# A change to a kernel

A Trainium2 kernel in raw Bass. Each change is traced through the code before it is run; then its result is given, and at the end why.

## The inputs

From the reference program:

~~~python
D_MODEL = 1024
BATCH = 1
SEQ = 256
DEPTH = 2
GRID_W = 64
CTX_LEN = 256
ROPE_BASE = 10000.0
NORM_EPS = 1e-6
LB_FLOOR = 1e-30
Q_BLOCK = 128
CHUNK = 64
GLA_HEADS = 4
GLA_DK = 32
GLA_DV = 64
GLA_GATE_RANK = 16
GLA_GATE_NORM = 16.0
HG_HEADS = 4
HG_DIM = 64
MLA_HEADS = 4
MLA_Q_RANK = 192
MLA_KV_RANK = 128
MLA_NOPE = 64
MLA_ROPE = 32
MLA_DV = 64
DIFF_HEADS = 4
DIFF_DQK = 32
DIFF_DV = 64
PEER_HEADS = 8
PEER_NKEYS = 128
PEER_N_EXPERTS = PEER_NKEYS * PEER_NKEYS
PEER_DQ = 256
PEER_TOPK = 16
TOKEN_BLOCK = 128
GLA_COLS = (GLA_HEADS * GLA_DK, GLA_HEADS * GLA_DK, GLA_HEADS * GLA_DV, GLA_HEADS * GLA_DV, GLA_GATE_RANK, GLA_GATE_RANK)
HG_COLS = (HG_HEADS * HG_DIM,) * 5
MLA_COLS = (MLA_Q_RANK, MLA_KV_RANK, MLA_ROPE)
DIFF_COLS = (DIFF_HEADS * 2 * DIFF_DQK, DIFF_HEADS * 2 * DIFF_DQK, DIFF_HEADS * DIFF_DV)
MIXER_COLS = (sum(GLA_COLS), sum(HG_COLS), sum(MLA_COLS), sum(DIFF_COLS))
IN_COLS = sum(MIXER_COLS)
~~~

The reference program's inputs, by name, type and shape:

~~~text
x: float32 [1, 256, 1024]
c: float32 [1, 1024]
ctx: float32 [1, 256, 1024]
c_ctx: float32 [1024]
ada_w: float32 [2, 1024, 6144]
ada_b: float32 [2, 6144]
norm_mix_g: float32 [2, 1024]
norm_ffn_g: float32 [2, 1024]
w_in: float32 [2, 1024, 3200]
w_out: float32 [2, 1024, 1024]
gla_gate_w: float32 [2, 2, 16, 128]
gla_gate_b: float32 [2, 2, 128]
gla_norm_g: float32 [2, 64]
hgrn_lb_raw: float32 [2, 256]
hgrn_norm_g: float32 [2, 64]
mla_q_norm_g: float32 [2, 192]
mla_kv_norm_g: float32 [2, 128]
mla_w_uq: float32 [2, 192, 384]
mla_w_ukv: float32 [2, 128, 512]
diff_lambda: float32 [2, 4, 32]
diff_norm_g: float32 [2, 64]
peer_wq: float32 [2, 1024, 2048]
peer_keys: float32 [2, 8, 2, 128, 128]
peer_u: float32 [2, 16384, 1024]
peer_v: float32 [2, 16384, 1024]
final_norm_g: float32 [1024]
~~~

## The kernel

This version passes the check below. Parts that the changes do not touch are left out, as marked.

~~~python
from contextlib import ExitStack
import itertools
import math
import numpy as np
import concourse.bass as bass
from concourse import mybir
F32 = mybir.dt.float32
F32R = mybir.dt.float32r
U32 = mybir.dt.uint32
BF16 = mybir.dt.bfloat16
I32 = mybir.dt.int32
ALU = mybir.AluOpType
ACT = mybir.ActivationFunctionType
AX = mybir.AxisListType.X
P = 128
# ... lines 16 to 21 left out
T = CTX + SEQ
TT = T // P
# ... lines 24 to 26 left out
GLA_DK = 32
# ... lines 28 to 33 left out
MLA_DQ = MLA_NOPE + MLA_ROPE
DIFF_DQK = 32
GATE0 = 0
HQ = 4
GQ, GK = 6, 7
# ... lines 39 to 45 left out
LEVELS = [64, 32, 16, 8, 4, 2, 1]
NL = len(LEVELS)
HALF = P // 2
UNITS = [((0, 0), (0, 1)), ((0, 2), (0, 3)), ((0, 4), (0, 5)), ((0, 6), (1, 6)),
         ((1, 0), (1, 1)), ((1, 2), (1, 3)), ((1, 4), (1, 5)), None]
NU = len(UNITS)
# ... lines 52 to 54 left out
NKEY = 128
TOPK = 16
# ... lines 57 to 59 left out
NEG = -3.0e38
# ... lines 61 to 64 left out
        self.sem, self.n = sem, 0
# ... lines 66 to 77 left out
def bc(ap, axis, n):
    ap = ap.unsqueeze(axis)
    shape = list(ap.shape)
    shape[axis] = n
    return ap.to_broadcast(shape)
def halves(ap, L, side):
    return ap.rearrange("p a (n two l) -> p a n two l", two=2, l=L)[:, :, :, side, :]
def mids(ap, L):
    ap = halves(ap, L, 1)[:, :, :, 0:1]
    return ap.to_broadcast([P, ap.shape[1], HALF // L, L])
def build(nc, d, out):
    ctx = ExitStack()
    layer_sems = []
    def sem(name):
        layer_sems.append(nc.alloc_semaphore(name=name))
        return layer_sems[-1]
# ... lines 94 to 97 left out
    def sb(st, name, shape, dt=F32, side=None):
        return st.enter_context(nc.sbuf_tensor(name, shape, dt, side=side))
    with ctx:
        ps = ctx.enter_context(nc.psum_tensor("ps", [P, 8, BANK], F32))
# ... lines 102 to 110 left out
        mask = sb(ctx, "mask", [P, 2 * NL, HALF], I32)
        maskd = sb(ctx, "maskd", [P, P], I32)
# ... lines 113 to 119 left out
        dve_chain = Chain(ctx.enter_context(nc.semaphore("dve_chain")))
        ada_slab_in = [ctx.enter_context(nc.semaphore(f"ada_slab_in{r}")) for r in range(2)]
        ada_bias_in, ada_zeroed, ada_row_mm, ada_row_ev, ada_col_mm, ada_added = (
            ctx.enter_context(nc.semaphore(f"ada_{x}")) for x in ("bias_in", "zeroed", "row_mm", "row_ev", "col_mm", "added"))
        ada_before = [0, 0, 0]
        class AdaPart:
# ... lines 126 to 150 left out
            def clear(self, dve):
                for r in range(1 if self.single else 2):
                    zeroed = nc.vector.memset(ps[:, self.banks[r], :], 0.0)
# ... lines 154 to 176 left out
            def evac(self, act, i):
                act.wait_ge(ada_row_mm, self.chunks0 + i + 1)
                if i >= 2:
                    act.wait_ge(ada_col_mm, self.chunks0 + i - 1)
                nc.scalar.activation(self.row[:, i % 2, :], ps[:, self.banks[i % 2], :], ACT.Copy).then_inc(ada_row_ev, 1)
            def add_bias(self, dve):
                dve.wait_ge(ada_bias_in, 16 * (self.part + 1))
                dve.wait_ge(ada_col_mm, self.chunks0 + self.n)
                got = ps[:, self.banks[2], 0:8 * self.n].rearrange("p (n v) -> p n v", v=2)
# ... lines 186 to 261 left out
        class FfnNorm:
# ... lines 263 to 297 left out
            def turn(self, pe, k):
# ... lines 299 to 318 left out
        def phase_proj(l, lo, hp, fm, tm, hk, cum, mix, summed):
# ... lines 320 to 329 left out
            g_in, sq_done, sum_done, root_done, scaled, full_hi, full_lo0, full_lo1, shifted = (
# ... lines 331 to 335 left out
            with ExitStack() as st:
# ... lines 337 to 362 left out
                with nc.Block() as block:
                    @block.sync
                    def _(sp):
                        if not summed:
                            sp.dma_start(gain[:], d["norm_mix_g"][l]).then_inc(g_in, 16)
                        for p, c in enumerate(order):
# ... lines 369 to 372 left out
                            if p == RW - 1 and summed:
                                for dst, src in const:
                                    sp.dma_start(dst[:], src).then_inc(consts_in, 16)
# ... lines 376 to 386 left out
                    def _(pe):
# ... lines 388 to 392 left out
                        for p, c in enumerate(order):
# ... lines 394 to 397 left out
                            for k in range(DC):
                                if p == 0:
                                    if k in POOL_K:
                                        pe.wait_ge(full_lo0, POOL_K.index(k) + 1)
# ... lines 402 to 406 left out
                            if p == Z_AT:
                                pe.wait_ge(loaded, 48)
                                pe.wait_ge(ev_done, order.index(CQ1) + 1)
# ... lines 410 to 426 left out
                    def _(act):
                        def evac(p):
                            act.wait_ge(mm_done, p + 1)
                            c = order[p]
                            x = own[c]
                            nc.scalar.activation(fm[:, c, x:T], ps[:, p % 4, 0:T - x], ACT.Silu if c < SILU_CHUNKS else ACT.Copy,
                                                 scale=GLA_DK ** -0.5 if c == GQ else 1.0).then_inc(ev_done, 1)
                        def high(p):
# ... lines 435 to 437 left out
                            nc.scalar.activation(wh[:, p % WB], slab[:, p % RW], ACT.Copy).then_inc(hi_done, 1)
# ... lines 439 to 447 left out
                        for k in range(DC):
                            act.wait_ge(scaled, k + 1)
# ... lines 450 to 452 left out
                        for p in range(FM):
# ... lines 454 to 457 left out
                            if p == GATE_AT + 2:
                                act.wait_ge(e_ready, 1)
                                nc.scalar.activation(lbe[:], lbe[:], ACT.Exp).then_inc(e_done, 1)
                                act.wait_ge(e_ready, 2)
                                nc.scalar.activation(e, e, ACT.Exp).then_inc(e_done, 1)
                            if p == GATE_AT + 4:
                                act.wait_ge(e_ready, 3)
                                nc.scalar.activation(ea, ea, ACT.Exp).then_inc(e_done, 1)
                                act.wait_ge(e_done, 3)
                                nc.scalar.activation(ea, ea, ACT.Ln, bias=onecol[:], scale=1.0).then_inc(l_done, 1)
                        evac(FM - 2)
                        evac(FM - 1)
                        for k in range(DC):
# ... lines 471 to 473 left out
                            nc.scalar.activation(th[:, k % 2], tslab[:, k % 2], ACT.Copy).then_inc(thi_done, 1)
# ... lines 475 to 487 left out
                    def _(dve):
                        def step(ins):
                            dve_chain(dve, ins)
                        def gates():
                            dve.wait_ge(loaded, 48)
                            step(nc.vector.tensor_tensor(lbs[:, 0], lbr[:, 0], lbr[:, 1], ALU.max))
                            nc.vector.tensor_tensor(lbe[:], lbr[:], bc(lbs[:, 0], 1, DEPTH), ALU.subtract).then_inc(e_ready, 1)
# ... lines 495 to 567 left out
                        step(nc.vector.tensor_tensor(amp[:], amp[:], bc(gain[:], 2, 2), ALU.mult))
# ... lines 569 to 574 left out
                        for k in range(DC):
# ... lines 576 to 578 left out
                            last.then_inc(scaled, 1)
# ... lines 580 to 597 left out
                        for n in range(NT):
                            dve.wait_ge(tend, n + 1)
                            cols = slice((n % 2) * TMC // 2, (n % 2 + 1) * TMC // 2)
                            nc.vector.tensor_copy(tm[:, n // 2, cols], ps[:, n, 0:TMC // 2])
        def phase_scan(l, lo, fm, tm, hk, cum, mix):
            t0 = lo // P
            nt = TT - t0
            xj = range(1 if t0 else 0, 2)
# ... lines 606 to 613 stand in the diff
            EN = 2 * (NU + 2)
            UNITS_OF = (4, 7)
            with ExitStack() as st:
                exq = sb(st, f"scan_exq{l}", [P, 2, 2, NL, TT * HALF])
                exk = sb(st, f"scan_exk{l}", [P, 2, NL, TT * HALF])
                lk = sb(st, f"scan_lk{l}", [P, 2, NL, TT, P])
                xq = sb(st, f"scan_xq{l}", [P, 2, 4, P])
                xk = sb(st, f"scan_xk{l}", [P, 2, 4, P])
                ksum = mix[:, 3, :]
# ... lines 623 to 628 stand in the diff
                    return fm[:, GK, :] if c == 0 else hk[:, 2 * dr + c - 1, :]
                def queries(c):
                    return fm[:, GQ if c == 0 else HQ + c - 1, :]
                def tiles(ap, L):
# ... lines 633 to 652 stand in the diff
                            last = eng.tensor_tensor(qa, mid, halves(before, L, 0), ALU.subtract)
                    return last
                def key_arguments(eng, c, dr):
                    cb = cum[:, 3 * dr + c, t0:TT]
                    before, upto = cb[:, :, 0:P], cb[:, :, 1:P + 1]
                    for i, L in enumerate(LEVELS):
                        mid, ka = mids(before, L), tiles(key_factors(c, dr, i), L)
                        if dr == 0:
                            last = eng.tensor_tensor(ka, mid, halves(upto, L, 0), ALU.subtract)
                        else:
                            last = eng.tensor_tensor(ka, halves(before, L, 1), mid, ALU.subtract)
                    return last
# ... lines 665 to 686 stand in the diff
                            nc.vector.tensor_tensor(tot2[:, j], cum[:, :, 2 * j, P], cum[:, :, 2 * j + 1, P], ALU.add)\
                                .then_inc(tot_done, 1)
                        def level_keys(c, dr):
                            k = keys(c, dr).rearrange("p (a t) -> p a t", a=TT)
                            if c:
                                dve.wait_ge(unit_mm, EN * (first[c] - 1) + 2 * (UNITS_OF[dr]))
# ... lines 693 to 699 stand in the diff
                            last.then_inc(ready, 1)
                        def joining_keys(c):
                            q = queries(c).rearrange("p (a t) -> p a t", a=TT)
                            for dr in range(2):
                                k = keys(c, dr).rearrange("p (a t) -> p a t", a=TT)
                                dve.wait_ge(xexp_done, 2 * c + dr + 1)
                                for j in xj:
                                    a, b = XQ_TILES[dr][j], XK_TILES[dr][j]
                                    nc.vector.tensor_tensor(xq[:, dr, j], xq[:, dr, j], q[:, a], ALU.mult)
                                    nc.vector.tensor_tensor(xk[:, dr, j], xk[:, dr, j], k[:, b], ALU.mult)
# ... lines 710 to 745 stand in the diff
                            query_arguments(nc.vector, 0, dr)
                            key_arguments(nc.vector, 0, dr).then_inc(arg_done, 1)
                        for dr in range(2):
                            level_keys(0, dr)
                        for pr in range(4):
# ... lines 751 to 770 stand in the diff
                            for dr in range(2):
                                s = 3 * dr + c
                                cb = cum[:, s]
                                tot = [cum[:, s, t, P:P + 1] for t in range(TT)]
                                tot01, tot23 = tot2[:, 0, s:s + 1], tot2[:, 1, s:s + 1]
                                if c == 0 and dr == 0:
                                    act.wait_ge(tot_done, 2)
                                if dr == 0:
                                    o = 1
                                    jobs = [(xq, 0, 1, 1.0, None), (xq, 1, 3, 1.0, None), (xq, 2, 2, 1.0, None), (xq, 3, 3, 1.0, tot[2]),
                                            (xk, 0, 0, -1.0, tot[0]), (xk, 1, 2, -1.0, tot[2]),
                                            (xk, 2, 0, -1.0, tot01), (xk, 3, 1, -1.0, tot[1])]
                                else:
                                    o = 0
                                    jobs = [(xq, 0, 0, -1.0, tot[0]), (xq, 1, 2, -1.0, tot[2]),
                                            (xq, 2, 2, -1.0, tot23), (xq, 3, 3, -1.0, tot[3]),
                                            (xk, 0, 1, 1.0, None), (xk, 1, 3, 1.0, None),
                                            (xk, 2, 0, 1.0, None), (xk, 3, 1, 1.0, tot[0])]
                                for buf, j, t, scale, bias in jobs:
                                    if j < 2 and j not in xj:
                                        continue
                                    src = cb[:, t, o:o + P]
                                    if bias is None:
                                        last = nc.scalar.activation(buf[:, dr, j], src, ACT.Exp, scale=scale)
                                    else:
                                        last = nc.scalar.activation(buf[:, dr, j], src, ACT.Exp, scale=scale, bias=bias)
                                last.then_inc(xexp_done, 1)
                        def evac(pr):
                            if pr >= 2:
                                act.wait_ge(o_mm, pr - 1)
                            for part in range(2):
                                for m in range(2):
                                    n = EN * pr + 2 * (NU + part) + m
                                    dst = joined((2 * pr + m) % 4, part)
                                    act.wait_ge(unit_mm, n + 1)
                                    if t0 and part == 0:
                                        two = ps[:, n % RB, :].rearrange("p (dr j t) -> p dr j t", dr=2, j=2)[:, :, 1, :]
                                        nc.scalar.activation(dst.rearrange("p (dr j t) -> p dr j t", dr=2, j=2)[:, :, 1, :],
                                                             two, ACT.Copy).then_inc(x_ev, 1)
                                    else:
                                        nc.scalar.activation(dst, ps[:, n % RB, :], ACT.Copy).then_inc(x_ev, 1)
# ... lines 812 to 830 stand in the diff
                        def bank_free(n):
                            if n < RB:
                                return
                            pr, e = (n - RB) // EN, (n - RB) % EN
                            if e < 2 * NU:
                                pe.wait_ge(unit_ev, 2 * NU * pr + e + 1)
                            else:
                                pe.wait_ge(x_ev, 4 * pr + e - 2 * NU + 1)
                        def scores(pr):
                            c = heads[2 * pr][0]
                            q = queries(c)
                            rows = [slice(p0, p0 + w) for _, p0, w in heads[2 * pr:2 * pr + 2]]
                            for u, unit in enumerate(UNITS):
                                n = EN * pr + 2 * u
                                bank_free(n)
                                bank_free(n + 1)
# ... lines 847 to 853 stand in the diff
                                        for m, r in enumerate(rows):
                                            mm = nc.tensor.matmul(ps[:, (n + m) % RB, t * P:(t + 1) * P], ksum[r, t * P:(t + 1) * P],
                                                                  q[r, t * P:(t + 1) * P], start=True, stop=True)
# ... lines 857 to 868 stand in the diff
                            bank_free(n)
                            bank_free(n + 1)
                            for dr in range(2):
                                for j in xj:
                                    o = (2 * dr + j) * P
                                    for m, r in enumerate(rows):
                                        mm = nc.tensor.matmul(ps[:, (n + m) % RB, o:o + P], xk[r, dr, j, :], xq[r, dr, j, :],
                                                              start=True, stop=True)
                                        if dr == 1 and j == 1:
                                            mm.then_inc(unit_mm, 1)
# ... lines 879 to 881 left out
                            for s in range(2):
                                for dr in range(2):
                                    for m, r in enumerate(rows):
                                        mm = nc.tensor.matmul(ps[:, (n + m) % RB, s * 256:(s + 1) * 256], xk[r, dr, 2 + s, :],
                                                              xq[r, dr, 2:4, :], start=(dr == 0), stop=(dr == 1))
                                        if s == 1 and dr == 1:
                                            mm.then_inc(unit_mm, 1)
                        def output(pr):
                            pe.wait_ge(unit_ev, 2 * NU * (pr + 1))
                            pe.wait_ge(x_ev, 4 * (pr + 1))
                            if pr >= 2:
                                pe.wait_ge(o_ev, pr - 1)
                            for t in range(t0, TT):
                                parts = [(t, None, 0)]
                                for dr in range(2):
                                    for j in range(2):
                                        if XQ_TILES[dr][j] == t:
                                            parts.append((XK_TILES[dr][j], 0, (2 * dr + j) * P))
                                if t >= 2:
                                    for s in range(2):
                                        parts.append((s, 1, s * 256 + (t - 2) * P))
                                for j, (s, part, o) in enumerate(parts):
                                    for m in range(2):
                                        h = 2 * pr + m
                                        sco = sc[:, h % 4, t, :] if part is None else joined(h % 4, part)[:, o:o + P]
                                        mm = nc.tensor.matmul(ps[64 * m:64 * m + 64, 6 + pr % 2, t * P:(t + 1) * P],
                                                              tm[:, s, h * DV:(h + 1) * DV], sco,
                                                              start=(j == 0), stop=(j == len(parts) - 1))
# ... lines 910 to 917 stand in the diff
            def __init__(self, st, l, fm):
                self.l = l
                self.w_in = [sem(f"out_w_in{l}_{r}") for r in range(self.RW)]
                self.hi_done, self.lo_done = (sem(f"out_{x}{l}") for x in ("hi", "lo"))
# ... lines 922 to 926 left out
            def high(self, act, c):
                act.wait_ge(self.w_in[c % self.RW], 16 * (c // self.RW + 1))
                nc.scalar.activation(self.wh[:, c % 2], self.slab[:, c % self.RW], ACT.Copy).then_inc(self.hi_done, 1)
# ... lines 930 to 933 left out
        def phase_attn(l, lo, fm, tm, mix, ada_part, ow):
            t0 = lo // P
            nt = TT - t0
            lam_init = 0.8 - 0.6 * math.exp(-0.3 * l)
            (loaded, sq_done, sum_done, n_done, qk_mm, qk_ev, rot_mm, rot_ev, prep_done, lam_e, lam_x, s_done, nm_done, exp_done,
             diag_done, t_done, ptc_done, pv_done, oev_done, root_done) = (
                sem(f"attn_{x}{l}") for x in ("loaded", "sq_done", "sum_done", "n_done", "qk_mm", "qk_ev", "rot_mm", "rot_ev",
                                              "prep_done", "lam_e", "lam_x", "s_done", "nm_done", "exp_done", "diag_done", "t_done",
# ... lines 942 to 948 left out
            ND = HEADS * nt
            ncomp = [2 if n < ND else 1 for n in range(NUN)]
            keys_of = [T if t0 + n % nt >= CTX // P else CTX for n in range(NUN)]
# ... lines 952 to 968 left out
            before = {items[i]: items[i - 1] for i in range(1, len(items))}
# ... lines 970 to 976 left out
            with ExitStack() as st:
# ... lines 978 to 1003 left out
                heads = sb(st, f"post_heads{l}", [P, 6, 12])
# ... lines 1005 to 1013 left out
                with nc.Block() as block:
                    @block.sync
                    def _(sp):
# ... lines 1017 to 1023 left out
                        sp.dma_start(heads[:], d["heads"]).then_inc(heads_in, 16)
# ... lines 1025 to 1036 left out
                    def _(act):
# ... lines 1038 to 1049 left out
                        nc.scalar.activation(lame[:], lame[:], ACT.Exp).then_inc(lam_x, 1)
                        def item(x):
# ... lines 1052 to 1058 left out
                            if x in INV_HIGH_AT:
# ... lines 1060 to 1066 left out
                                nc.scalar.activation(rs_hi[:, lo:], (drs if j else hrs)[:, lo:], ACT.Copy).then_inc(inv_hi, 1)
# ... lines 1068 to 1073 left out
                            if n < HEADS:
                                nc.scalar.activation(qh[0:MLA_DQ, n, lo:], ps[0:MLA_DQ, 7, lo:], ACT.Copy).then_inc(qk_ev, 1)
                            elif n < 2 * HEADS:
                                nc.scalar.activation(kh[0:64, n - HEADS], ps[0:64, 7, :], ACT.Copy).then_inc(qk_ev, 1)
                            else:
                                nc.scalar.activation(vm[:, n - 2 * HEADS], ps[:, 7, 0:HEADS * DV], ACT.Copy).then_inc(qk_ev, 1)
                        def exps(n):
                            for c in range(ncomp[n]):
                                j = c0[n] + c
                                act.wait_ge(nm_done, j + 1)
                                if n >= 2:
                                    act.wait_ge(t_done, n - 1)
                                ns = keys_of[n]
                                scale = (DIFF_DQK if n < ND else MLA_DQ) ** -0.5
                                nc.scalar.activation(pr[:, n % 2, c, 0:ns], ps[:, 2 * (n % 2) + c, 0:ns], ACT.Exp, scale=scale,
                                                     bias=nm[:, j:j + 1], accum_out=rsum[:, j:j + 1]).then_inc(exp_done, 1)
                        def turned(n):
# ... lines 1091 to 1094 left out
                            nc.scalar.activation(pt[:, n % 2, 0:ns], ps[:, 4 + n % 2, 0:ns], ACT.Copy).then_inc(ptc_done, 1)
                        def evac(h):
                            act.wait_ge(pv_done, nt * (h + 1))
                            p0 = 64 * (h % 2)
                            nc.scalar.activation(mix[p0:p0 + 64, 4 + (h + HEADS) % (2 * HEADS) // 2, lo:], ps[p0:p0 + 64, 6, lo:],
                                                 ACT.Copy).then_inc(oev_done, 1)
# ... lines 1101 to 1115 left out
                    def _(pe):
                        def turn_pairs(n, bank):
                            rows, x = rots[n]
                            nc.tensor.matmul(ps[rows, bank, 0:SEQ], rotp[rows, rows], x, start=True, stop=True).then_inc(rot_mm, 1)
# ... lines 1120 to 1135 left out
                        def item(x):
# ... lines 1137 to 1139 left out
                            if it in before:
                                pe.wait_ge(*evacuated(before[it]))
# ... lines 1142 to 1172 left out
                        def scores(n):
# ... lines 1174 to 1180 left out
                            for c in range(ncomp[n]):
                                if n >= 2:
                                    pe.wait_ge(exp_done, c0[n - 1])
# ... lines 1184 to 1190 left out
                        def turn(n):
# ... lines 1192 to 1199 left out
                        def values(n):
# ... lines 1201 to 1206 left out
                            p0 = 64 * (h % 2)
# ... lines 1208 to 1231 left out
                    def _(dve):
# ... lines 1233 to 1291 left out
                        def maxima(n):
                            ns = keys_of[n]
                            scale = (DIFF_DQK if n < ND else MLA_DQ) ** -0.5
# ... lines 1295 to 1334 left out
        def add_gated(l, k, which, src, lo, hi=T):
# ... lines 1336 to 1343 left out
        def phase_out(l, lo, mix, ow, norm, q):
            ready = [0, 1, 2, 3, 6, 7, 4, 5]
# ... lines 1346 to 1426 left out
        def phase_route(l, lo, hp, hT, norm, q, ada_part, sparse, eid, gate, iT=None, jT=None, gT=None):
# ... lines 1428 to 1443 left out
            with ExitStack() as st:
# ... lines 1445 to 1472 left out
                with nc.Block() as block:
# ... lines 1474 to 1590 left out
                    def _(dve):
                        def step(ins):
                            dve_chain(dve, ins)
                        def top16(vals, ids, src, tmp):
                            tiles = range(nt)
# ... lines 1596 to 1687 left out
        def phase_stream(l, lo, hp, hT, norm, q):
# ... lines 1689 to 1692 left out
            NS = PH * TOPK
# ... lines 1694 to 1707 left out
            with ExitStack() as st:
# ... lines 1709 to 1740 left out
                with nc.Block() as block:
# ... lines 1742 to 1823 left out
                    def _(act):
# ... lines 1825 to 1846 left out
                        def exps(j):
                            act.wait_ge(top_done, j + 1)
                            nc.scalar.activation(best[:, j], best[:, j], ACT.Exp, bias=nbest[:, j:j + 1],
                                                 accum_out=esum[:, j:j + 1]).then_inc(x_done, 1)
# ... lines 1851 to 1913 left out
                    def _(dve):
# ... lines 1915 to 1917 left out
                        def route(j):
                            t, h = j // PH, j % PH
                            two = range(2)
                            score = [s_sb[:, 2 * h + k, t] for k in two]
                            first, rest = best[:, j, 0:8], best[:, j, 8:16]
                            flat, cut = cand[:].rearrange("p a b -> p (a b)"), s2[:].rearrange("p a k -> p (a k)")
                            dve.wait_ge(s_ev, 2 * h + 2)
                            got = [after(nc.vector.max(top[:, k, 0:8], score[k])) for k in two]
# ... lines 1926 to 1929 left out
                            got = [after(nc.vector.match_replace(s2[:, k], top[:, k, 0:8], score[k], NEG)) for k in two]
# ... lines 1931 to 1935 left out
                            for k in two:
                                wait(got[k])
                                done = after(nc.vector.max_index(idx[:, k, 8:16], top[:, k, 8:16], s2[:, k]))
# ... lines 1939 to 1943 left out
                            done = after(nc.vector.max(first, flat))
# ... lines 1945 to 1947 left out
                            done = after(nc.vector.match_replace(cut, first, flat, NEG))
                            yield
                            wait(done)
                            done = after(nc.vector.max(rest, cut))
                            yield
                            wait(done)
                            done = after(nc.vector.max_index(sel[:, 8:16], rest, cut))
# ... lines 1955 to 1958 left out
                            done = after(nc.vector.tensor_scalar(sela[:, 1], sel[:], 15, None, ALU.bitwise_and))
                            yield
                            wait(done)
                            done = after(nc.vector.tensor_copy(self_[:], sela[:].rearrange("p j k -> p (j k)")))
                            yield
                            wait(done)
                            done = after(nc.vector.tensor_tensor(eq[:], bc(self_[:], 2, TOPK), bc(iota[:, 0:TOPK], 1, 2 * TOPK), ALU.is_equal))
# ... lines 1966 to 1968 left out
                            done = after(nc.vector.tensor_tensor(e4, e4, bc(idf[:], 2, TOPK), ALU.mult))
                            yield
                            wait(done)
                            done = after(nc.vector.tensor_reduce(ij[:].rearrange("p j k -> p (j k)"), eq[:], AX, ALU.add))
# ... lines 1973 to 2035 left out
        def phase_experts(l, lo, hp, lent, hT, eid, gate, iT, jT, gT):
# ... lines 2037 to 2043 left out
            NS = PH * TOPK
# ... lines 2045 to 2067 left out
            with ExitStack() as st:
# ... lines 2069 to 2086 left out
                with nc.Block() as block:
# ... lines 2088 to 2173 left out
                    def _(act):
# ... lines 2175 to 2182 left out
                        def table(u):
# ... lines 2184 to 2191 left out
                            got = ps[:, 4 * (u % 2):4 * (u % 2) + 4, :].rearrange("p b (t i) -> p i (b t)", i=NKEY)
                            nc.scalar.activation(stage[:, b % 2, :, o:o + U], got, ACT.Copy).then_inc(g_ev, 1)
                        def weight(s):
# ... lines 2195 to 2197 left out
                            nc.scalar.activation(dots[:, s:s + 1], dots[:, s:s + 1], ACT.Copy,
                                                 scale=gate[:, s // NS, s % NS:s % NS + 1]).then_inc(swt_done, 1)
# ... lines 2200 to 2333 left out
def constants():
# ... lines 2335 to 2353 left out
    heads = np.zeros((P, 6, 12), np.float32)
# ... lines 2355 to 2360 left out
    mask = np.zeros((P, 2 * NL, HALF), np.int32)
    s = np.arange(P)[:, None]
    for dr in range(2):
        for i, L in enumerate(LEVELS):
# ... lines 2365 to 2419 left out
~~~

## The check

Each version is built for the chip and then run in the instruction-level simulator with its race detector on. The run must end, and the outputs must be finite and agree with the reference within bounds. A version can fail by a data race, a semaphore race, a deadlock, NaN or inf, wrong values, a read of memory that it has not written, or a refusal by the build. The simulator fills memory that was never written with NaN and refuses most reads of bytes that still belong to an earlier tile.

## Change 1, to the kernel above

~~~diff
--- before.py
+++ after.py
@@ -606,8 +606,8 @@
             arg_done, exp_done, xexp_done, ready, unit_mm, unit_ev, x_ev, o_mm, o_ev = (
                 sem(f"scan_{x}{l}") for x in ("arg_done", "exp_done", "xexp_done", "ready", "unit_mm", "unit_ev",
                                               "x_ev", "o_mm", "o_ev"))
-            zeroed, tot_done, pool_arg, pool_key, x_ready = (
-                sem(f"scan_{x}{l}") for x in ("zeroed", "tot_done", "pool_arg", "pool_key", "x_ready"))
+            zeroed, tot_done, pool_arg, x_ready, q_scaled, q_masked, even_copied = (
+                sem(f"scan_{x}{l}") for x in ("zeroed", "tot_done", "pool_arg", "x_ready", "q_scaled", "q_masked", "even_copied"))
             heads = [(0, GLA_DK * h, GLA_DK) for h in range(4)] + [(1 + h // 2, 64 * (h % 2), 64) for h in range(4)]
             first = [0, 2, 3, 4]
             RB = 6
@@ -623,6 +623,7 @@
                 tot2 = sb(st, f"scan_tot2{l}", [P, 2, 6])
                 sc = sb(st, f"scan_sc{l}", [P, 4, TT, P])
                 scx = sb(st, f"scan_scx{l}", [P, 2, 2, BANK])
+                turn = sb(st, f"scan_turn{l}", [P, 2])
                 def joined(h, part):
                     return scx[:, h, part] if h % 4 < 2 else mix[:, 4 + 2 * (h % 2) + part, :]
                 def keys(c, dr):
@@ -633,20 +634,22 @@
                     return ap[:, t0 * HALF:].rearrange("p (a n l) -> p a n l", a=nt, l=L)
                 key_room = [x.rearrange("p a t -> p (a t)").rearrange("p (i n) -> p i n", n=TT * HALF)
                             for x in (fm[:, HZ:HZ + 4, :], mix[:, 0:3, :])]
+                def query_factors(c, dr):
+                    return exk[:, dr] if c == 1 else exq[:, 0, dr]
                 def key_factors(c, dr, i):
                     if c != 1:
-                        return exk[:, dr, i]
+                        return (exq[:, 1, dr] if c else exk[:, dr])[:, i]
                     x = NL * dr + i
                     return key_room[0][:, x] if x < 8 else key_room[1][:, x - 8]
                 def key_ranges(c, dr):
                     if c != 1:
-                        return [exk[:, dr]]
+                        return [exq[:, 1, dr] if c else exk[:, dr]]
                     return [key_room[0][:, 7:8], key_room[1]] if dr else [key_room[0][:, 0:NL]]
                 def query_arguments(eng, c, dr):
                     cb = cum[:, 3 * dr + c, t0:TT]
                     before, upto = cb[:, :, 0:P], cb[:, :, 1:P + 1]
                     for i, L in enumerate(LEVELS):
-                        mid, qa = mids(before, L), tiles(exq[:, c % 2, dr, i], L)
+                        mid, qa = mids(before, L), tiles(query_factors(c, dr)[:, i], L)
                         if dr == 0:
                             last = eng.tensor_tensor(qa, halves(upto, L, 1), mid, ALU.subtract)
                         else:
@@ -665,22 +668,25 @@
                 def scale_queries(eng, c, dr):
                     q = queries(c).rearrange("p (a t) -> p a t", a=TT)
                     for i, L in enumerate(LEVELS):
-                        qa = tiles(exq[:, c % 2, dr, i], L)
+                        qa = tiles(query_factors(c, dr)[:, i], L)
                         last = eng.tensor_tensor(qa, qa, halves(q[:, t0:], L, 1 - dr), ALU.mult)
                     return last
                 with nc.Block() as block:
                     @block.gpsimd
                     def _(pool):
+                        for m in range(2):
+                            for p0 in range(0, P, 32):
+                                nc.gpsimd.memset(turn[p0:p0 + 32, m:m + 1], 1.0 if p0 // 32 % 2 == m else 0.0)
                         nc.gpsimd.memset(lk[:], 0.0).then_inc(zeroed, 1)
-                        pool.wait_ge(ready, 2)
+                        pool.wait_ge(x_ready, 1)
                         for dr in range(2):
                             query_arguments(nc.gpsimd, 1, dr)
                             key_arguments(nc.gpsimd, 1, dr).then_inc(pool_arg, 1)
-                        for dr in range(2):
-                            key_arguments(nc.gpsimd, 2, dr).then_inc(pool_key, 1)
+                        pool.wait_ge(ready, 4)
                         for dr in range(2):
                             pool.wait_ge(unit_mm, EN * (first[1] - 1) + 2 * UNITS_OF[dr])
-                            query_arguments(nc.gpsimd, 2, dr).then_inc(pool_arg, 1)
+                            query_arguments(nc.gpsimd, 2, dr)
+                            key_arguments(nc.gpsimd, 2, dr).then_inc(pool_arg, 1)
                     @block.vector
                     def _(dve):
                         for j in range(2):
@@ -693,7 +699,9 @@
                             else:
                                 dve.wait_ge(zeroed, 1)
                             dve.wait_ge(exp_done, 2 * c + dr + 1)
-                            scale_queries(nc.vector, c, dr)
+                            scaled = scale_queries(nc.vector, c, dr)
+                            if c == 0:
+                                scaled.then_inc(q_scaled, 1)
                             for i, L in enumerate(LEVELS):
                                 last = nc.vector.tensor_tensor(halves(lk[:, dr, i, t0:], L, dr), tiles(key_factors(c, dr, i), L),
                                                                halves(k[:, t0:], L, dr), ALU.mult)
@@ -710,36 +718,56 @@
                                 nc.vector.tensor_tensor(xq[:, dr, 2:4], xq[:, dr, 2:4], q[:, 2:4], ALU.mult)
                                 nc.vector.tensor_tensor(xk[:, dr, 2:4], xk[:, dr, 2:4], k[:, 0:2], ALU.mult)
                             nc.vector.tensor_tensor(ksum[:, lo:], keys(c, 0)[:, lo:], keys(c, 1)[:, lo:], ALU.add).then_inc(x_ready, 1)
+                        def copy_level(pr, u, j, m):
+                            dr, i = UNITS[u][j]
+                            L = LEVELS[i]
+                            h = 2 * pr + m
+                            bank = (EN * pr + 2 * u + (j if pr < first[1] else m)) % RB
+                            if pr < first[1]:
+                                got = ps[:, bank].rearrange("p (a m t) -> p a m t", a=TT, m=2)[:, t0:, m, :]
+                                got = got.rearrange("p a (n l) -> p a n l", l=L)
+                            else:
+                                got = ps[:, bank, j * 256 + t0 * HALF:(j + 1) * 256].rearrange("p (a n l) -> p a n l", a=nt, l=L)
+                            msk = bc(mask[:, NL * dr + i].rearrange("p (n l) -> p n l", l=L), 1, nt)
+                            return nc.vector.copy_predicated(halves(sc[:, h % 4, t0:], L, 1 - dr), msk, got)
+                        def gather_joint(pr, u):
+                            for j in range(2):
+                                n = 2 * u + j
+                                dve.wait_ge(unit_mm, EN * pr + n + 1)
+                                if 2 * NU * pr + n:
+                                    dve.wait_ge(even_copied, 2 * (NU - 1) * pr + n)
+                                copy_level(pr, u, j, 0).then_inc(even_copied, 1)
+                                if 2 * NU * pr + n:
+                                    dve.wait_ge(unit_ev, 2 * NU * pr + n)
+                                copy_level(pr, u, j, 1).then_inc(unit_ev, 1)
+                        def gather_apart(pr, u):
+                            for m in range(2):
+                                dve.wait_ge(unit_mm, EN * pr + 2 * u + m + 1)
+                                dve.wait_ge(unit_ev, 2 * NU * pr + 2 * u + m - 1)
+                                if u == 0 and pr >= 2:
+                                    dve.wait_ge(o_mm, pr - 1)
+                                dve_chain(dve, copy_level(pr, u, 0, m))
+                                copy_level(pr, u, 1, m).then_inc(unit_ev, 1)
+                        def gather_diagonal(pr):
+                            u = NU - 1
+                            for m in range(2):
+                                n = EN * pr + 2 * u + m
+                                dve.wait_ge(unit_mm, n + 1)
+                                dve.wait_ge(unit_ev, 2 * NU * pr + 2 * u + (0 if pr < first[1] else m - 1))
+                                nc.vector.copy_predicated(sc[:, (2 * pr + m) % 4, t0:], bc(maskd[:], 1, nt),
+                                                          ps[:, n % RB, lo:].rearrange("p (a t) -> p a t", a=nt)).then_inc(unit_ev, 1)
                         def gather(pr):
-                            for u, unit in enumerate(UNITS):
-                                for m in range(2):
-                                    n = EN * pr + 2 * u + m
-                                    done = 2 * NU * pr + 2 * u + m
-                                    h = 2 * pr + m
-                                    dst = sc[:, h % 4]
-                                    dve.wait_ge(unit_mm, n + 1)
-                                    if done >= 2:
-                                        dve.wait_ge(unit_ev, done - 1)
-                                    if u == 0 and pr >= 2:
-                                        dve.wait_ge(o_mm, pr - 1)
-                                    if unit is None:
-                                        nc.vector.copy_predicated(dst[:, t0:], bc(maskd[:], 1, nt),
-                                                                  ps[:, n % RB, lo:].rearrange("p (a t) -> p a t", a=nt)).then_inc(unit_ev, 1)
-                                        continue
-                                    for j, (dr, i) in enumerate(unit):
-                                        L = LEVELS[i]
-                                        got = ps[:, n % RB, j * 256 + t0 * HALF:(j + 1) * 256].rearrange("p (a n l) -> p a n l", a=nt, l=L)
-                                        msk = bc(mask[:, NL * dr + i].rearrange("p (n l) -> p n l", l=L), 1, nt)
-                                        copied = nc.vector.copy_predicated(halves(dst[:, t0:], L, 1 - dr), msk, got)
-                                        if j == 0:
-                                            dve_chain(dve, copied)
-                                        else:
-                                            copied.then_inc(unit_ev, 1)
-                                c = heads[2 * pr][0]
-                                if u == 3 and pr == first[c]:
+                            c = heads[2 * pr][0]
+                            for u in range(NU - 1):
+                                if c == 0:
+                                    gather_joint(pr, u)
+                                else:
+                                    gather_apart(pr, u)
+                                if u == (6 if c == 1 else 3) and pr == first[c]:
                                     joining_keys(c)
-                                if u == 4 and pr + 1 == first[c + 1] and c < 2:
+                                if u == (6 if c == 1 else 4) and pr + 1 == first[c + 1] and c < 2:
                                     level_keys(c + 1, 0)
+                            gather_diagonal(pr)
                             if pr + 1 == first[c + 1] and c < 2:
                                 level_keys(c + 1, 1)
                         for dr in range(2):
@@ -751,20 +779,24 @@
                             gather(pr)
                     @block.scalar
                     def _(act):
-                        def exps(c):
-                            for dr in range(2):
-                                if c:
-                                    act.wait_ge(pool_arg, 2 * (c - 1) + dr + 1)
-                                else:
-                                    act.wait_ge(arg_done, dr + 1)
-                                if c == 2:
-                                    act.wait_ge(pool_key, dr + 1)
-                                e = exq[:, c % 2, dr, :, t0 * HALF:]
-                                nc.scalar.activation(e, e, ACT.Exp)
-                                for room in key_ranges(c, dr):
-                                    e = room[:, :, t0 * HALF:]
-                                    last = nc.scalar.activation(e, e, ACT.Exp)
-                                last.then_inc(exp_done, 1)
+                        def exps(c, dr):
+                            if c:
+                                act.wait_ge(pool_arg, 2 * (c - 1) + dr + 1)
+                            else:
+                                act.wait_ge(arg_done, dr + 1)
+                            e = query_factors(c, dr)[:, :, t0 * HALF:]
+                            nc.scalar.activation(e, e, ACT.Exp)
+                            for room in key_ranges(c, dr):
+                                e = room[:, :, t0 * HALF:]
+                                last = nc.scalar.activation(e, e, ACT.Exp)
+                            last.then_inc(exp_done, 1)
+                        def part_queries(dr):
+                            if dr == 0:
+                                act.wait_ge(zeroed, 1)
+                            act.wait_ge(q_scaled, dr + 1)
+                            even, odd = (exq[:, m, dr, :, t0 * HALF:] for m in range(2))
+                            nc.scalar.activation(odd, even, ACT.Copy, scale=turn[:, 1:2])
+                            nc.scalar.activation(even, even, ACT.Copy, scale=turn[:, 0:1]).then_inc(q_masked, 1)
                         def joining_exps(c):
                             if c:
                                 act.wait_ge(unit_mm, EN * first[c])
@@ -812,19 +844,25 @@
                         def out(pr):
                             act.wait_ge(o_mm, pr + 1)
                             nc.scalar.activation(mix[:, pr, lo:], ps[:, 6 + pr % 2, lo:], ACT.Copy).then_inc(o_ev, 1)
-                        exps(0)
-                        for c in range(3):
-                            joining_exps(c)
-                            for pr in range(first[c], first[c + 1]):
-                                if pr == 0:
-                                    exps(1)
-                                if c == 1:
-                                    exps(2)
-                                evac(pr)
-                                if pr == 1:
-                                    act.wait_ge(ready, 4)
-                                if pr:
-                                    out(pr - 1)
+                        for dr in range(2):
+                            exps(0, dr)
+                        for dr in range(2):
+                            part_queries(dr)
+                        joining_exps(0)
+                        exps(1, 0)
+                        evac(0)
+                        exps(1, 1)
+                        evac(1)
+                        act.wait_ge(ready, 4)
+                        out(0)
+                        joining_exps(1)
+                        for dr in range(2):
+                            exps(2, dr)
+                        evac(2)
+                        out(1)
+                        joining_exps(2)
+                        evac(3)
+                        out(2)
                         out(3)
                     @block.tensor
                     def _(pe):
@@ -847,7 +885,11 @@
                                 if pr == first[c] and u in (0, 3):
                                     dr = u // 3
                                     pe.wait_ge(ready, 2 * c + dr + 1)
+                                    if c == 0:
+                                        pe.wait_ge(q_masked, dr + 1)
                                 if unit is None:
+                                    if pr:
+                                        output(pr - 1)
                                     if pr == first[c]:
                                         pe.wait_ge(x_ready, c + 1)
                                     for t in range(t0, TT):
@@ -857,12 +899,20 @@
                                             if t == TT - 1:
                                                 mm.then_inc(unit_mm, 1)
                                     continue
+                                if c == 0:
+                                    two = slice(64 * pr, 64 * pr + 64)
+                                    for j, (dr, i) in enumerate(unit):
+                                        for t in range(t0, TT):
+                                            mm = nc.tensor.matmul(ps[:, (n + j) % RB, t * P:(t + 1) * P], lk[two, dr, i, t, :],
+                                                                  exq[two, :, dr, i, t * HALF:(t + 1) * HALF], start=True, stop=True)
+                                        mm.then_inc(unit_mm, 1)
+                                    continue
                                 for j, (dr, i) in enumerate(unit):
                                     for t in range(t0, TT):
                                         o = j * 256 + t * HALF
                                         for m, r in enumerate(rows):
                                             mm = nc.tensor.matmul(ps[:, (n + m) % RB, o:o + HALF], lk[r, dr, i, t, :],
-                                                                  exq[r, c % 2, dr, i, t * HALF:(t + 1) * HALF], start=True, stop=True)
+                                                                  query_factors(c, dr)[r, i, t * HALF:(t + 1) * HALF], start=True, stop=True)
                                             if j == 1 and t == TT - 1:
                                                 mm.then_inc(unit_mm, 1)
                             n = EN * pr + 2 * NU
@@ -910,8 +960,6 @@
                             mm.then_inc(o_mm, 1)
                         for pr in range(4):
                             scores(pr)
-                            if pr:
-                                output(pr - 1)
                         output(3)
         class OutWeights:
             RW = 4
~~~

### Trace

1. Hunks, in order.
- Semaphores: `pool_key` goes; `q_scaled`, `q_masked`, `even_copied` come.
- New SBUF tensor `turn`, [128, 2] fp32.
- `query_factors`: c=1 queries move to `exk[:, dr]`, c=0 and 2 use `exq[:, 0, dr]`; c=2 keys move to `exq[:, 1, dr]`.
- Pool: memsets of `turn`; waits become `x_ready` 1 and `ready` 4.
- `level_keys` increments `q_scaled` for c=0.
- `gather` splits into joint, apart and diagonal forms (`sc`, banks 0-5); c=1 hooks move to u=6.
- ACT: `exps` per dr, new `part_queries`, new order.
- PE: `q_masked` wait, `output(pr - 1)` moves to u=7, two-head matmul for c=0.

2. Constants: NU=8, EN=20, RB=6, `first = [0, 2, 3, 4]`; the `a=TT` rearrange of a 512-column bank with m=2 and t=64 gives TT=4.

3. `turn`: eight memsets of 32 partitions cover both columns, on disjoint bytes. `zeroed` sits on the later `lk` memset. The Trainium skill's GPSIMD Engine Reference warns that consecutive Pool instructions are no barrier between cores, and says completion needs all eight cores. Each core starts an instruction after finishing its share of the one before, so `zeroed` covers `turn`. ACT reads it behind `act.wait_ge(zeroed, 1)`. An SBUF [128,1] scale pointer is legal on ScalarE.

4. Values of the joint matmul. Column 0 of `turn` is 1 on partitions 0-31 and 64-95, column 1 on 32-63 and 96-127. For pr=0, `two` is 0:64: head 0 survives in `even`, head 1 in `odd`. For pr=1 the same holds for heads 2 and 3. `odd` is issued first, from the unmasked `even`. The moving operand is [64, 2, 64], 128 columns ordered (m, t), written to `t * P:(t + 1) * P`; `copy_level` reads `p (a m t)` and the bank `(EN * pr + 2 * u + j) % RB`, equal to PE's `(n + j) % RB`. Columns below `t0 * HALF` are neither written nor read. Layouts agree.

5. Neighbours in `part_queries`. DVE's scaling reaches ACT by `q_scaled` dr+1. The first activation reads `even`; the second overwrites it with no wait between. Is that a race? It is a write after a read on one engine; neither instruction reads the other's output. The Trainium skill's PSUM page states that ScalarE and VectorE queues are strict FIFO, so the second starts after the first and walks the same elements in the same order. The skill's measured same-engine hazard is read after write; on write after read it does not say. This stays a possible report, not a shown one. `q_masked` on the second instruction covers `odd` by the same FIFO order; PE waits for 1 at u=0 and 2 at u=3, where `(1, 6)` first needs dr=1.

6. Pool's writes to `exk` (c=1 queries). The earlier readers are `level_keys(0, dr)`, ending at `ready` 2. PE waits `ready` 2 at u=3, DVE waits `unit_mm` 7 and 8 in `gather_joint(0, 3)`, then `joining_keys(0)` raises `x_ready` 1, which Pool waits for. Ordered. The chain onward is `pool_arg` 1,2, `exp_done` 3,4, `ready` 3,4; nothing writes `exk` later.

7. Pool's writes to both halves of `exq` (c=2). PE reads dr=0 through unit 3 of pr=1, `unit_mm` 20+8=28, and dr=1 through unit 6, 20+14=34. The joint path increments once per j, two per unit, so the counts hold. Pool waits 28 and 34 exactly. The removed `pool_key` wait is replaced: `pool_arg` 3,4 now sits on `key_arguments`, issued after `query_arguments`, and covers both as in step 3.

8. `gather_joint` counts. pr=0, n=0: waits `unit_mm` 1 only. n=1: `even_copied` 1, `unit_ev` 1. n=13: both 13. pr=1, n=0: `even_copied` 14 (14 issued), `unit_ev` 16 (14 plus two diagonals). n=13: 27 and 29. Every wait names the previous copy of its chain. `gather_diagonal(0)` waits `unit_ev` 14 for both m; that increment is on the copy after the last even copy, which covers `sc[:, 0]` by FIFO order. `gather_apart(2, 0)` waits 31 and 32, as the old `done - 1` did.

9. Banks. `unit_ev` 2u+j+1 now marks the second read of bank (2u+j)%6, and `bank_free` waits `2 * NU * pr + e + 1` for that bank. For n=6, e=0, it waits 1: both reads of bank 0 were issued by then. A bank takes one row tile between two `bank_free` waits. `output` keeps banks 6 and 7, behind `o_ev` pr-1.

10. Deadlock, first half. ACT: `exps(0, ·)`, `part_queries` (needs `q_scaled`, which needs only `exp_done` 1,2 and `zeroed`), `joining_exps(0)`. DVE reaches `x_ready` 1 after u=3. Pool gives `pool_arg` 1,2. `evac(0)` needs `unit_mm` 17-20, behind `x_ready` 1 and `unit_ev` 11-14. `scores(1)` at n=22 needs `x_ev` 1,2 from `evac(0)`. At u=7 `output(0)` needs `unit_ev` 16 and `x_ev` 4, both earlier. `level_keys(1, 0)` needs 28 and `exp_done` 3; `level_keys(1, 1)` needs 34 and `exp_done` 4, issued before `evac(1)`. `ready` reaches 4.

11. Second half. `gather_apart(2, 0)` waits `o_mm` 1, given in `scores(1)`. `scores(2)` at u=7 runs `output(1)` (`unit_ev` 32, `x_ev` 8), then waits `x_ready` 2 from `joining_keys(1)` at u=6, which needs `xexp_done` 4; ACT gives it after `unit_mm` 40. `level_keys(2, 0)` needs 48 and `exp_done` 5; Pool needs only `ready` 4 and 28. `scores(3)` at n=60 needs `unit_ev` 47,48 and `ready` 5, none waiting on pr=3. `joining_exps(2)` follows `evac(2)` and `out(1)` and waits 60. `output(2)` needs `x_ev` 12 and `o_ev` 1; `output(3)` needs `x_ev` 16 and `o_ev` 2. No cycle appears.

12. Reused bytes. `out(0)` to `out(2)` overwrite `key_room[1]` after `act.wait_ge(ready, 4)`. `ksum`, `xq`, `xk` are rewritten behind `unit_mm` 40 and 60. `evac(2)` and `evac(3)` wait `o_mm` 1 and 2 before overwriting what `output(0)` and `output(1)` read. `lk` rewrites wait 28, 34, 48, 54.

13. Space: `turn` adds 8 bytes a partition and the semaphores grow by two per call; the totals depend on lines left out.

14. Weighing. No certain fault was found: counts, banks and layouts agree, and every cross-engine access has a wait chain. The riskiest new access is the in-place masking of `even` straight after `odd` reads it, held only by ScalarE's FIFO order; its cross-engine sides are closed by `act.wait_ge(q_scaled, dr + 1)` and `pe.wait_ge(q_masked, dr + 1)`. A race report there is the likeliest failure, a space refusal a distant second. The version is expected to pass.

Verdict before the run: it passes the check (chance of passing: 70 in 100).

### Result

The version failed with a data race.

~~~text
RaceCondition: Serialization hazard (Pool instruction with Q7 core 0 writing SBUF partitions 32-47 then Pool instruction with Q7 core 2 writing SBUF partitions 32-47): the earlier instruction is Pool instruction #20 and engine Pool is only synchronized with Pool instructions through #14 when the current instruction issues; two Q7 cores both reading, or both writing, the same 16 SBUF partitions at the same time can corrupt data and hang the Pool engine (seen on trn2 hardware). Make the Pool engine wait for the earlier instruction's completion before it issues the current one.
Earlier instruction:
I-1357 :  PL Memset out=[dt.float32@scan_turn0_set+65:[[2, 32], [1, 1]]] mode=Const constant=1065353216 
Current instruction:
I-1360 :  PL Memset out=[dt.float32@scan_lk0_set:[[7168, 128], [1, 7168]]] mode=Const constant=0  update:S[scan_zeroed0]++1
~~~

## Trying a fix

Both named instructions are Pool memsets. The earlier, #20, is the sixth `turn` memset (m=1, p0=32, value 1.0). Cores count from its start partition, so core 0 writes partitions 32-47. The current one is `nc.gpsimd.memset(lk[:], 0.0)`; it starts at partition 0, so core 2 writes them. Pool is synchronized only through #14, before the eight `turn` memsets, #15 to #22. The change's added line `nc.gpsimd.memset(turn[p0:p0 + 32, m:m + 1], ...)` sets this off. Step 3 wrongly treated each core as keeping its partitions. A completion wait before `lk`, or no Pool instruction with an offset start, would do. VectorE is chosen because its memsets precede the scaling behind `q_scaled`, which ACT already awaits; no new semaphore is needed. The other printed Pool operands in this phase start at partition 0.

~~~diff
--- before.py
+++ after.py
@@ -675,7 +675,4 @@
                     @block.gpsimd
                     def _(pool):
-                        for m in range(2):
-                            for p0 in range(0, P, 32):
-                                nc.gpsimd.memset(turn[p0:p0 + 32, m:m + 1], 1.0 if p0 // 32 % 2 == m else 0.0)
                         nc.gpsimd.memset(lk[:], 0.0).then_inc(zeroed, 1)
                         pool.wait_ge(x_ready, 1)
@@ -690,4 +687,7 @@
                     @block.vector
                     def _(dve):
+                        for m in range(2):
+                            for p0 in range(0, P, 32):
+                                nc.vector.memset(turn[p0:p0 + 32, m:m + 1], 1.0 if p0 // 32 % 2 == m else 0.0)
                         for j in range(2):
                             nc.vector.tensor_tensor(tot2[:, j], cum[:, :, 2 * j, P], cum[:, :, 2 * j + 1, P], ALU.add)\
~~~

Pool now begins with the `lk` memset at partition 0, so its cores keep their own partitions. ACT reads `turn` only after `q_scaled`, raised by a later VectorE instruction, which covers the memsets by queue order. No semaphore count or space total changes. The main remaining risk is a second fault hidden by the first, such as the in-place masking of `even` after `odd` reads it. A pass is likelier than not. Chance of passing: 77 in 100.

The patched version passed the check.

The run confirms that the pair with `lk` is gone and that nothing behind it fails the check; the patched version was not run on a chip. VectorE now fills `turn`, so that work leaves Pool, and no other part of the change is given up. The cause says "Step 3 wrongly treated each core as keeping its partitions"; step 3 spoke only of each core finishing its own share before its next instruction.

## Why change 1 failed

The deciding rule comes from the message: two Q7 cores must not both read, or both write, the same 16 SBUF partitions at once, even in different tensors. The Trainium skill's GPSIMD Engine Reference agrees that consecutive Pool instructions are no barrier between cores. Before the change the `lk` memset was the first instruction of this Pool block, so no memset with an offset start preceded it in the block. The message says the hazard was seen on trn2.

The trace in hindsight. Step 3 visited the memsets and left the fault open. Its sentence "Each core starts an instruction after finishing its share of the one before, so `zeroed` covers `turn`" is about ScalarE's read, and the message does not contradict it. It orders each core only against itself. The step noted "disjoint bytes" for the eight memsets, and never asked which core serves which partitions when a slice starts at 32, 64 or 96. It had itself cited the warning that Pool order is no barrier.

Step 5 called the in-place masking of `even` a possible report, and step 14 wrongly made it the likeliest failure. The patched version keeps those two activations, so the simulator does not object; that settles nothing about the chip. Step 7's "covers both as in step 3" stands, and those instructions all span 128 partitions, so the reported overlap between cores does not arise among them. The counts in steps 7 to 12 recount correctly.

To carry over. The Q7 cores are counted from the start partition of the operand. When a change puts two Pool compute instructions near each other whose operands start at different partitions and share partitions, check for a completion wait between them where both read or both write those partitions, even in different tensors.
